# Opening weight split: the rounded high part of unit 1 moves from the scalar engine to GpSimd

A Trainium2 kernel in raw Bass, reviewed for correctness before it was run.

## The reference

~~~python
import math
import jax, jax.numpy as jnp
from jax import lax
import numpy as np
D_MODEL = 1024
BATCH = 1
SEQ = 256
DEPTH = 2
N_MIXERS = 2
N_CONV_LAYERS = (DEPTH + 1) // 2
N_SSD_LAYERS = DEPTH // 2
RMS_EPS = 1e-6
FFN_RESIDUAL_WEIGHT = 0.5
D_FF = 2816
SC_WIDTH = 3
SSD_EXPAND = 2
D_INNER = SSD_EXPAND * D_MODEL
SSD_HEAD_DIM = 64
SSD_HEADS = D_INNER // SSD_HEAD_DIM
SSD_GROUPS = 8
SSD_HPG = SSD_HEADS // SSD_GROUPS
D_STATE = 128
SSD_CONV_WIDTH = 4
SSD_CONV_DIM = D_INNER + 2 * SSD_GROUPS * D_STATE
SSD_IN_DIM = D_INNER + SSD_CONV_DIM + SSD_HEADS
SSD_CHUNK = 128
N_MEM = 256
XA_HEADS = 4
XA_HEAD_DIM = D_MODEL // XA_HEADS
kernel_name = "hybrid_shortconv_ssd_macaron_memxattn"
def _rmsnorm(x, g):
    xf = x.astype(jnp.float32)
    y = xf * lax.rsqrt(jnp.mean(xf * xf, axis=-1, keepdims=True) + RMS_EPS)
    return (y * g.astype(jnp.float32)).astype(x.dtype)
def _swiglu(h, w_gate_up, w_down):
    g, u = jnp.split(h @ w_gate_up, 2, axis=-1)
    return (jax.nn.silu(g) * u) @ w_down
def _causal_depthwise_conv(x, kernel):
    k = kernel.shape[0]
    return lax.conv_general_dilated(
        x, kernel[:, None, :].astype(x.dtype), window_strides=(1,),
        padding=[(k - 1, 0)], dimension_numbers=("NWC", "WIO", "NWC"),
        feature_group_count=x.shape[-1])
def _short_conv_mixer(h, w_in, kernel, w_out):
    b_gate, c_gate, v = jnp.split(h @ w_in, 3, axis=-1)
    return (b_gate * _causal_depthwise_conv(c_gate * v, kernel)) @ w_out
def _segsum_exp(a_cum):
    q = a_cum.shape[-1]
    diff = a_cum[..., :, None] - a_cum[..., None, :]
    mask = jnp.tril(jnp.ones((q, q), dtype=bool))
    return jnp.exp(jnp.where(mask, diff, -jnp.inf))
def _ssd_mixer(h, w_in, conv_kernel, conv_bias, dt_bias, a_log, d_skip, gate_norm, w_out):
    f32 = jnp.float32
    bsz, seq, _ = h.shape
    nc = seq // SSD_CHUNK
    z, xbc, dt = jnp.split(h @ w_in, [D_INNER, D_INNER + SSD_CONV_DIM], axis=-1)
    xbc = jax.nn.silu(_causal_depthwise_conv(xbc, conv_kernel) + conv_bias)
    xs, bm, cm = jnp.split(xbc, [D_INNER, D_INNER + SSD_GROUPS * D_STATE], axis=-1)
    dt = jax.nn.softplus(dt.astype(f32) + dt_bias.astype(f32))
    a = -jnp.exp(a_log.astype(f32))
    da = (dt * a).reshape(bsz, nc, SSD_CHUNK, SSD_GROUPS, SSD_HPG)
    da = da.transpose(0, 3, 4, 1, 2)
    a_cum = jnp.cumsum(da, axis=-1)
    x = xs.astype(f32).reshape(bsz, nc, SSD_CHUNK, SSD_GROUPS, SSD_HPG, SSD_HEAD_DIM)
    xdt = x * dt.reshape(bsz, nc, SSD_CHUNK, SSD_GROUPS, SSD_HPG)[..., None]
    bm = bm.astype(f32).reshape(bsz, nc, SSD_CHUNK, SSD_GROUPS, D_STATE)
    cm = cm.astype(f32).reshape(bsz, nc, SSD_CHUNK, SSD_GROUPS, D_STATE)
    decay = _segsum_exp(a_cum)
    cb = jnp.einsum("bclgn,bcsgn->bgcls", cm, bm)
    y_diag = jnp.einsum("bgcls,bgrcls,bcsgrp->bclgrp", cb, decay, xdt)
    decay_states = jnp.exp(a_cum[..., -1:] - a_cum)
    states = jnp.einsum("bcsgn,bgrcs,bcsgrp->bcgrpn", bm, decay_states, xdt)
    chunk_decay = jnp.exp(a_cum[..., -1])
    def step(prev, inp):
        st, dec = inp
        return prev * dec[..., None, None] + st, prev
    init = jnp.zeros((bsz, SSD_GROUPS, SSD_HPG, SSD_HEAD_DIM, D_STATE), f32)
    _, prev_states = lax.scan(step, init, (jnp.moveaxis(states, 1, 0),
                                           jnp.moveaxis(chunk_decay, -1, 0)))
    y_off = jnp.einsum("bclgn,cbgrpn,bgrcl->bclgrp", cm, prev_states, jnp.exp(a_cum))
    y = y_diag + y_off + x * d_skip.astype(f32).reshape(SSD_GROUPS, SSD_HPG)[:, :, None]
    y = y.reshape(bsz, seq, D_INNER) * jax.nn.silu(z.astype(f32))
    yg = y.reshape(bsz, seq, SSD_GROUPS, D_INNER // SSD_GROUPS)
    yg = yg * lax.rsqrt(jnp.mean(yg * yg, axis=-1, keepdims=True) + RMS_EPS)
    y = yg.reshape(bsz, seq, D_INNER) * gate_norm.astype(f32)
    return y.astype(h.dtype) @ w_out
def _memory_cross_attn(h, mem_n, w_q, w_kv, w_o):
    f32 = jnp.float32
    bsz, seq, _ = h.shape
    q = (h @ w_q).reshape(bsz, seq, XA_HEADS, XA_HEAD_DIM)
    k, v = jnp.split(mem_n @ w_kv, 2, axis=-1)
    k = k.reshape(bsz, N_MEM, XA_HEADS, XA_HEAD_DIM)
    v = v.reshape(bsz, N_MEM, XA_HEADS, XA_HEAD_DIM)
    s = jnp.einsum("bshd,bmhd->bhsm", q.astype(f32), k.astype(f32)) * (XA_HEAD_DIM ** -0.5)
    p = jax.nn.softmax(s, axis=-1)
    o = jnp.einsum("bhsm,bmhd->bshd", p, v.astype(f32)).reshape(bsz, seq, D_MODEL)
    return o.astype(h.dtype) @ w_o
def setup_inputs(seed: int = 0) -> dict:
    key = jax.random.key(seed)
    ks = iter(jax.random.split(key, 32))
    f32 = jnp.float32
    def nrm(shape, fan_in):
        return jax.random.normal(next(ks), shape, f32) * (fan_in ** -0.5)
    def gain(shape):
        return 1.0 + 0.02 * jax.random.normal(next(ks), shape, f32)
    x = jax.random.normal(next(ks), (BATCH, SEQ, D_MODEL), f32)
    mem = jax.random.normal(next(ks), (BATCH, N_MEM, D_MODEL), f32)
    ffn_norm = gain((DEPTH, 2, D_MODEL))
    ffn_w_gate_up = nrm((DEPTH, 2, D_MODEL, 2 * D_FF), D_MODEL)
    ffn_w_down = nrm((DEPTH, 2, D_FF, D_MODEL), D_FF)
    mix_norm = gain((DEPTH, D_MODEL))
    conv_w_in = nrm((N_CONV_LAYERS, D_MODEL, 3 * D_MODEL), D_MODEL)
    conv_kernel = nrm((N_CONV_LAYERS, SC_WIDTH, D_MODEL), SC_WIDTH)
    conv_w_out = nrm((N_CONV_LAYERS, D_MODEL, D_MODEL), D_MODEL)
    ssd_w_in = nrm((N_SSD_LAYERS, D_MODEL, SSD_IN_DIM), D_MODEL)
    ssd_conv_kernel = nrm((N_SSD_LAYERS, SSD_CONV_WIDTH, SSD_CONV_DIM), SSD_CONV_WIDTH)
    ssd_conv_bias = 0.02 * jax.random.normal(next(ks), (N_SSD_LAYERS, SSD_CONV_DIM), f32)
    dt0 = jnp.exp(jax.random.uniform(next(ks), (N_SSD_LAYERS, SSD_HEADS), f32)
                  * (math.log(0.1) - math.log(0.001)) + math.log(0.001))
    dt0 = jnp.maximum(dt0, 1e-4)
    ssd_dt_bias = dt0 + jnp.log(-jnp.expm1(-dt0))
    ssd_a_log = jnp.log(jax.random.uniform(next(ks), (N_SSD_LAYERS, SSD_HEADS), f32, 1.0, 16.0))
    ssd_d_skip = gain((N_SSD_LAYERS, SSD_HEADS))
    ssd_gate_norm = gain((N_SSD_LAYERS, D_INNER))
    ssd_w_out = nrm((N_SSD_LAYERS, D_INNER, D_MODEL), D_INNER)
    xa_norm = gain((DEPTH, D_MODEL))
    xa_mem_norm = gain((DEPTH, D_MODEL))
    xa_w_q = nrm((DEPTH, D_MODEL, D_MODEL), D_MODEL)
    xa_w_kv = nrm((DEPTH, D_MODEL, 2 * D_MODEL), D_MODEL)
    xa_w_o = nrm((DEPTH, D_MODEL, D_MODEL), D_MODEL)
    final_norm = gain((D_MODEL,))
    return {
        "x": x, "mem": mem,
        "ffn_norm": ffn_norm, "ffn_w_gate_up": ffn_w_gate_up, "ffn_w_down": ffn_w_down,
        "mix_norm": mix_norm,
        "conv_w_in": conv_w_in, "conv_kernel": conv_kernel, "conv_w_out": conv_w_out,
        "ssd_w_in": ssd_w_in, "ssd_conv_kernel": ssd_conv_kernel, "ssd_conv_bias": ssd_conv_bias,
        "ssd_dt_bias": ssd_dt_bias, "ssd_a_log": ssd_a_log, "ssd_d_skip": ssd_d_skip,
        "ssd_gate_norm": ssd_gate_norm, "ssd_w_out": ssd_w_out,
        "xa_norm": xa_norm, "xa_mem_norm": xa_mem_norm, "xa_w_q": xa_w_q,
        "xa_w_kv": xa_w_kv, "xa_w_o": xa_w_o,
        "final_norm": final_norm,
    }
def reference(x, mem, ffn_norm, ffn_w_gate_up, ffn_w_down, mix_norm,
              conv_w_in, conv_kernel, conv_w_out,
              ssd_w_in, ssd_conv_kernel, ssd_conv_bias, ssd_dt_bias, ssd_a_log,
              ssd_d_skip, ssd_gate_norm, ssd_w_out,
              xa_norm, xa_mem_norm, xa_w_q, xa_w_kv, xa_w_o, final_norm):
    for i in range(DEPTH):
        x = x + FFN_RESIDUAL_WEIGHT * _swiglu(_rmsnorm(x, ffn_norm[i, 0]),
                                              ffn_w_gate_up[i, 0], ffn_w_down[i, 0])
        h = _rmsnorm(x, mix_norm[i])
        j = i // N_MIXERS
        if i % N_MIXERS == 0:
            y = _short_conv_mixer(h, conv_w_in[j], conv_kernel[j], conv_w_out[j])
        else:
            y = _ssd_mixer(h, ssd_w_in[j], ssd_conv_kernel[j], ssd_conv_bias[j],
                           ssd_dt_bias[j], ssd_a_log[j], ssd_d_skip[j],
                           ssd_gate_norm[j], ssd_w_out[j])
        x = x + y
        x = x + _memory_cross_attn(_rmsnorm(x, xa_norm[i]), _rmsnorm(mem, xa_mem_norm[i]),
                                   xa_w_q[i], xa_w_kv[i], xa_w_o[i])
        x = x + FFN_RESIDUAL_WEIGHT * _swiglu(_rmsnorm(x, ffn_norm[i, 1]),
                                              ffn_w_gate_up[i, 1], ffn_w_down[i, 1])
    return _rmsnorm(x, final_norm)
_drawn_inputs = setup_inputs
def setup_inputs(seed=0):
    import zlib
    import numpy as np
    out = dict(_drawn_inputs(seed))
    spreads = {}
    factors = {'ffn_norm': 3.138,
     'ssd_conv_bias': 3.611,
     'ssd_d_skip': 8.0,
     'ssd_gate_norm': 4.805,
     'xa_norm': 8.0,
     'xa_mem_norm': 8.0,
     'final_norm': 2.825}
    for name, (base, spread) in spreads.items():
        noise = np.random.default_rng([zlib.crc32(name.encode()), seed]).standard_normal(out[name].shape)
        drawn = base * np.exp(spread * noise) if base else spread * noise
        out[name] = __import__('jax').numpy.asarray(drawn.astype(out[name].dtype))
    for name, factor in factors.items():
        out[name] = (out[name] * factor).astype(out[name].dtype)
    return out
~~~

## The kernel before

This version passed the check below.

Parts that the change does not touch are left out, as marked.

~~~python
from contextlib import ExitStack
import numpy as np
import concourse.bass as bass
from concourse import mybir
F32 = mybir.dt.float32
F32R = mybir.dt.float32r
ALU = mybir.AluOpType
ACT = mybir.ActivationFunctionType
AX = mybir.AxisListType
P = 128
SEQ = 256
D_MODEL = 1024
KT = D_MODEL // P
D_FF = 2816
FT = D_FF // P
N_MEM = 256
HEADS = 4
HEAD_W = D_MODEL // HEADS
GROUPS = 8
HPG = 4
HD = 64
SSD_HEADS = GROUPS * HPG
CHUNK = 128
D_INNER = SSD_HEADS * HD
IT = D_INNER // P
GW = D_INNER // GROUPS
EPS = 1e-6
UNIT_W = KT * P
DOWN_W = FT // 2 * P
SLOTS = 4
AHEAD = 3
HALF_W = UNIT_W // 2
X_CHUNKS = [(0, 1), (1, 2), (2, 4), (4, 6), (6, 8)]
N_NORMS = 11
C_GAIN = 0
C_EYE = C_GAIN + N_NORMS * KT
C_CONVK = C_EYE + P
C_SSDK = C_CONVK + KT * 3
C_SSDB = C_SSDK + 32 * 4
C_GATE = C_SSDB + 32
C_DTB = C_GATE + IT
C_ALOG = C_DTB + SSD_HEADS
C_DSKIP = C_ALOG + SSD_HEADS
C_TRI = C_DSKIP + SSD_HEADS
C_ALL = C_TRI + P
NORM_MIX0, NORM_XA0, NORM_MIX1, NORM_XA1, NORM_FINAL, NORM_MEM = 1, 2, 5, 6, 8, 9
PHASES = [
    ("gu0", 44, UNIT_W), ("down0", 16, DOWN_W), ("conv_in", 24, UNIT_W), ("conv_out", 8, UNIT_W),
    ("q0", 8, UNIT_W), ("k0", 8, UNIT_W), ("v0", 8, UNIT_W), ("o0", 8, UNIT_W),
    ("gu1", 44, UNIT_W), ("down1", 16, DOWN_W), ("gu2", 44, UNIT_W), ("down2", 16, DOWN_W),
    ("dt", 1, UNIT_W), ("z", 16, UNIT_W), ("xbc", 32, UNIT_W), ("ssd_out", 16, UNIT_W),
    ("q1", 8, UNIT_W), ("k1", 8, UNIT_W), ("v1", 8, UNIT_W), ("o1", 8, UNIT_W),
    ("gu3", 44, UNIT_W), ("down3", 16, DOWN_W),
]
LAST_NORM = 8
# ... lines 56 to 65 left out
def trunk(nc, x_t, mem_t, small, w_gu, w_down, w_conv_in, w_conv_out, w_z, w_xbc, w_dt, w_ssd_out,
# ... lines 67 to 71 left out
    with ExitStack() as ctx:
        def sb(name, shape, dt=F32):
            return ctx.enter_context(nc.sbuf_tensor(name, shape, dt))
# ... lines 75 to 79 left out
        def sem(name):
            return ctx.enter_context(nc.semaphore(name))
# ... lines 82 to 85 left out
        a_hi, a_lo, a_lo_at = a[:, 0], a[:, 1], a_hi_at + 4 * FT * SEQ
        raw = sb("raw", [P, SLOTS, DOWN_W])
        w_hi, w_hi_at = zip(*(sb_at(f"w_hi{s}", [P, DOWN_W], F32R) for s in range(SLOTS)))
        w_lo, w_lo_at = zip(*(sb_at(f"w_lo{s}", [P, DOWN_W], F32R) for s in range(SLOTS)))
        mark = nc.sbuf_base
# ... lines 91 to 105 left out
        probs_all = nc.alloc_sbuf_tensor_at("probs", [P, HEADS, 2, N_MEM], F32, offset=at[0])
        probs = [probs_all[:, h] for h in range(HEADS)]
        m = over("m", [P, 2 * HPG * CHUNK])
        rows = over("rows", [P, SEQ])
        cb = over("cb", [P, SEQ])
        assert at[0] <= nc.sbuf_base
        cst = sb("cst", [P, C_ALL])
        ones = sb("ones", [P, P])
        ssq, sq = sb("ssq", [P, SEQ]), [sb(f"sq{i}", [P, SEQ]) for i in range(3)]
        rms, rms_k, rms_mem = sb("rms", [P, SEQ]), sb("rms_k", [P, SEQ]), sb("rms_mem", [P, SEQ])
        t1_all, t2_all, gate_all = (sb(n, [P, 2, SEQ]) for n in ("t1", "t2", "gate"))
        t1, t2, gate = ([t[:, i] for i in range(2)] for t in (t1_all, t2_all, gate_all))
        padded = sb("padded", [P, 4 + SEQ])
        acc = [sb(f"acc{i}", [P, SEQ]) for i in range(2)]
        corr = [sb(f"corr{i}", [P, SEQ]) for i in range(2)]
        pt_hi, pt_lo = a_hi[:, 16:18, :], a_lo[:, 16:18, :]
        tile = 4 * SEQ
        m = [m[:, :], f32_at("m1", 2 * HPG * CHUNK, a_hi_at + 16 * tile)]
        c_t = [f32_at(f"c_t{i}", SEQ, at_) for i, at_ in enumerate((a_hi_at + 20 * tile, a_hi_at + 21 * tile, a_lo_at + 20 * tile))]
        mx, neg_mx, tot, inv_tot = (sb(n, [P, 2]) for n in ("mx", "neg_mx", "tot", "inv_tot"))
        act_xbc = [raw[:, s, UNIT_W:UNIT_W + SEQ] for s in range(4)]
        b_nat = [f32_at(f"b_nat{i}", P, at_ + 4 * UNIT_W) for i, at_ in enumerate((w_hi_at[0], w_lo_at[0]))]
        state = f32_at("state", GW, w_hi_at[2] + 4 * UNIT_W)
        xn = sb("xn", [P, 2, GW])
        xd = sb("xd", [P, 2, GW])
        normed = [t[:, i] for t in (t1_all, t2_all, gate_all, xd) for i in range(2)]
        y_off, xs = t1
        y = [t2_all, sb("y1", [P, 2, GW])]
        sq_y, zs = sq[2], gate_all
        mem_sq, mem_ssq = acc
        var_y, rms_y, sum_y = (sb(n, [P, 2, 2]) for n in ("var_y", "rms_y", "sum_y"))
        rms_n, rms_mem_n, var_n, root_n = (sb(n, [P, 2]) for n in ("rms_n", "rms_mem_n", "var_n", "root_n"))
        root_y = sb("root_y", [P, 2, 2])
        H = SSD_HEADS
        d = {n: sb("dt_" + n, [P, 2, H]) for n in ("sp", "nacum")}
        for i, n in enumerate(("x", "abs", "e", "u", "ln", "c", "inv")):
            c0 = UNIT_W + SEQ + i % 2 * 2 * H
            d[n] = raw[:, i // 2, c0:c0 + 2 * H].rearrange("p (c h) -> p c h", c=2)
        a_exp, e_acum, dsd, rest = (sb(n, [P, H]) for n in ("a_exp", "e_acum", "dsd", "rest"))
        da = corr[1][:, :].rearrange("p (c h) -> p c h", c=2)
        tri = cst[:, C_TRI:C_TRI + P]
        bank = [ctx.enter_context(nc.psum_tensor(f"bank{i}", [P, 512], F32)) for i in range(8)]
        mem_in, gain_in, cst_in = sem("mem_in"), sem("gain_in"), sem("cst_in")
        x_in = {k0: sem(f"x_in{k0}") for k0, _ in X_CHUNKS}
        half_in = [sem(f"half_in{n}") for n in range(2)]
        hi_half, lo_half, eye_in = sem("hi_half"), sem("lo_half"), sem("eye_in")
        landed = [sem(f"landed{s}") for s in range(SLOTS)]
        hi_ready, lo_ready = sem("hi_ready"), sem("lo_ready")
        unit_done = sem("unit_done")
        evac = [sem(f"evac{b}") for b in range(4)]
        corr_ready, t_ready = sem("corr_ready"), sem("t_ready")
        silu_ready = sem("silu_ready")
        ahi_ready, a_ready = sem("ahi_ready"), sem("a_ready")
        x_ready = sem("x_ready")
        hhi_ready, h_ready = sem("hhi_ready"), sem("h_ready")
        sq_ready, ssq_step, mem_step = sem("sq_ready"), sem("ssq_step"), sem("mem_step")
        ss_done, rms_n_ready, spread_done, rms_ready = (sem(n) for n in ("ss_done", "rms_n_ready", "spread_done", "rms_ready"))
        ones_set, pads_set = sem("ones_set"), sem("pads_set")
        dve_step, act_step, pool_step = sem("dve_step"), sem("act_step"), sem("pool_step")
        mem_hi, mem_lo = sem("mem_hi"), sem("mem_lo")
        kv_hi, k_ready = sem("kv_hi"), sem("k_ready")
        scaled_ready = sem("scaled_ready")
        s_done, max_ready, exp_ready, probs_ready = sem("s_done"), sem("max_ready"), sem("exp_ready"), sem("probs_ready")
        pt_done, pthi_ready, pt_ready = sem("pt_done"), sem("pthi_ready"), sem("pt_ready")
        o_done, ohi_ready, o_ready = sem("o_done"), sem("ohi_ready"), sem("o_ready")
        dt_sum, dt_done, dt_x, dt_e, dt_u, dt_ln = (sem(n) for n in ("dt_sum", "dt_done", "dt_x", "dt_e", "dt_u", "dt_ln"))
        da_ready = sem("da_ready")
        acum_done, acum_ready, acum_exp, dsd_ready = sem("acum_done"), sem("acum_ready"), sem("acum_exp"), sem("dsd_ready")
        rows_ready, rows_out = sem("rows_ready"), sem("rows_out")
        spread_in = [sem(f"spread_in{g}") for g in range(GROUPS)]
        diff_ready, decay_ready = sem("diff_ready"), sem("decay_ready")
        normed_ready, nhi_ready, nh_ready = sem("normed_ready"), sem("nhi_ready"), sem("nh_ready")
        conv_begun, xbc_ready, y_added = (sem(n) for n in ("conv_begun", "xbc_ready", "y_added"))
        cb_done, cb_ready, bn_ready, m_ready = sem("cb_done"), sem("cb_ready"), sem("bn_ready"), sem("m_ready")
        xt_done, xn_ready, xd_ready, xs_ready = sem("xt_done"), sem("xn_ready"), sem("xd_ready"), sem("xs_ready")
        state_done, st_ready = sem("state_done"), sem("st_ready")
        yoff_ready, ysum_ready, rmsy_ready = sem("yoff_ready"), sem("ysum_ready"), sem("rmsy_ready")
        y_done, yo_done, zs_ready, y_ready, ysq_ready, yn_ready = (
            sem(n) for n in ("y_done", "yo_done", "zs_ready", "y_ready", "ysq_ready", "yn_ready"))
        yt_done, yhi_ready, yt_ready = sem("yt_done"), sem("yhi_ready"), sem("yt_ready")
        scaled, turned = sem("scaled"), sem("turned")
        var_ready, root_ready = sem("var_ready"), sem("root_ready")
        out_ready, out_ready_act, out_landed = sem("out_ready"), sem("out_ready_act"), sem("out_landed")
        def at_least(eng, s, value):
            if isinstance(value, int) and value <= 0:
                return
            eng.wait_ge(s, value)
        def gain(b, k):
            return cst[:, C_GAIN + b * KT + k:C_GAIN + b * KT + k + 1]
        def col(c0, i):
            return cst[:, c0 + i:c0 + i + 1]
        def bank_use(phase, t, banks=4):
            return t % banks, uses[phase][t % banks] + t // banks
        FFN_A = {0: 0, 1: FT + KT + KT, 2: 2 * FT + 2 * KT, 3: 3 * FT + 3 * KT}
        KV_PARTS = KT + 4
        CONV_SCALED, Q_SCALED = 0, KT - 1
        CONV_A, Q_A = FT, {0: FT + KT, 1: 3 * FT + 2 * KT}
        X_COUNT = {n: KT * i for i, n in enumerate(("down0", "conv_out", "down1", "down2", "down3"))}
# ... lines 204 to 211 left out
        OUT_NORM = {"down0": 1, "conv_out": 2, "o0": 3, "down1": 4, "down2": 5, "ssd_out": 6, "o1": 7, "down3": 8}
        SS_INDEX = {0: 0, "mem": 1, 1: 2, 2: 3, 3: 4, 4: 5, 5: 6, 6: 7, 7: 8, 8: 9}
# ... lines 214 to 217 left out
        LAST_TILE = ("down3", KT - 1)
# ... lines 219 to 223 left out
        FINAL_BANKS = ((2, 3), (5, 6))
        OUT_CHUNKS = ((0, 256), (256, 512), (512, 1024))
        def final_source(t, c0, c1):
            return bank[FINAL_BANKS[t][c0 // 512]][:, c0 % 512:c0 % 512 + c1 - c0]
        H_FIRST = [KT * b for b in range(LAST_NORM)]
        H_NORMED = 8
        PAIRS = GROUPS * HPG // 2
        SPREAD_FIRST = 9
        def decays_by(s):
            return min(PAIRS, max(0, 2 * (s - 5)))
        SSD_UNITS = 4 * GROUPS + KT
        SSD_STEPS = SSD_UNITS + 2
        LATE, LAST_ROOT = 5, 7
        TAIL = {"y": {7: 35}, "zs": {7: 36}, "state": {7: 36}, "y_add": {7: 36}, "yo": {6: 34, 7: 36}, "yoff": {6: 35, 7: 37},
                "square": {6: 36, 7: 38}, "root": {6: 37, 7: 38}, "yn": {5: 35, 6: 37, 7: 38}, "yt": {5: 35, 6: 38, 7: 39}, "a_rest": {5: 36, 6: 39, 7: 40}}
        STEADY = {"cb": 4, "xt": 5, "b_nat": 5, "m0": 5, "m1": 6, "xn": 6, "y": 9, "zs": 9, "state": 10, "y_add": 10, "yo": 11,
# ... lines 240 to 248 left out
        def _(sp):
            def load(n, src, i=0):
                at_least(sp, lo_ready, n - SLOTS + 1 + SLOTS * i)
                sp.dma_start(raw[:, n % SLOTS, 0:width[n]], src).then_inc(landed[n % SLOTS], 16)
            def load_x(k0, k1):
                sp.dma_start(x[:, k0:k1, :], x_t[:, k0:k1, :]).then_inc(x_in[k0], 16)
            def load_start(w):
                load_x(0, 1)
                load_x(1, 2)
                load_x(2, 4)
                sp.dma_start(raw[:, 1, 0:HALF_W], w[1][:, 0:HALF_W]).then_inc(half_in[1], 16)
                load_x(4, 6)
                load_x(6, 8)
                sp.dma_start(raw[:, 1, HALF_W:UNIT_W], w[1][:, HALF_W:UNIT_W]).then_inc(landed[1], 16)
                sp.wait_ge(x_in[2], 16)
                for n in range(2, SLOTS):
# ... lines 265 to 316 left out
        def _(act):
            def copy(out, in_, scale=1.0):
                return nc.scalar.activation(out, in_, ACT.Copy, scale=scale)
            def split(n, i=0):
                if n >= n_units:
                    return
                s = n % SLOTS
                act.wait_ge(landed[s], 16 * (n // SLOTS + 1) + 16 * i)
                at_least(act, unit_done, n - SLOTS + 1 + SLOTS * i)
                copy(w_hi[s][:, 0:width[n]], raw[:, s, 0:width[n]]).then_inc(hi_ready, 1)
            def norm(b):
                act.wait_ge(spread_done, SS_INDEX[b] + 1)
# ... lines 329 to 623 left out
                        nc.scalar.activation(zs[:, :, :], z[:, :, g * GW:g * GW + GW], ACT.Silu).then_inc(zs_ready, 1)
                    if ("square", t) in due:
                        g = due["square", t]
                        act.wait_ge(y_ready, g + 1)
                        at_least(act, rmsy_ready, g - 1)
                        for c in range(2):
                            if g or c:
                                act.wait_ge(ysq_ready, 2 * g + c)
                            nc.scalar.activation(sq_y[:, :], y[g % 2][:, c, :], ACT.Square,
                                                 accum_out=sum_y[:, g % 2, c:c + 1]).then_inc(ysq_ready, 1)
                for k in range(KT):
                    split(nx + SSD_UNITS + k + AHEAD)
                    act.wait_ge(*x_signal("ssd_out", k))
                    new_h(OUT_NORM["ssd_out"], k)
                    square(OUT_NORM["ssd_out"], k)
            def silu_xbc(G, q):
                b, use = bank_use("xbc", q)
                act.wait_ge(evac[b], use + G + 1)
                if q == 0:
                    at_least(act, cb_done, 2 * G)
                elif q == 1:
                    at_least(act, yo_done, G - 2)
                else:
                    at_least(act, xt_done, G)
                out = c_t[G % 3] if q == 1 else act_xbc[q]
                nc.scalar.activation(out, acc[q % 2][:, :], ACT.Silu).then_inc(xbc_ready, 1)
            nc.scalar.dma_start(cst[:, 0:C_EYE], small[:, 0:C_EYE]).then_inc(gain_in, 16)
            nc.scalar.dma_start(raw[:, 0, 0:HALF_W], w_gu[0][0][:, 0:HALF_W]).then_inc(half_in[0], 16)
            act.wait_ge(ones_set, 1)
            copy(corr[0][:, 0:P], ones[:, :])
            nc.scalar.dma_start(raw[:, 0, HALF_W:UNIT_W], w_gu[0][0][:, HALF_W:UNIT_W]).then_inc(landed[0], 16)
            def half_split(n, part):
                if part == 0:
                    act.wait_ge(half_in[n], 16)
                    copy(w_hi[n][:, 0:HALF_W], raw[:, n, 0:HALF_W]).then_inc(hi_half, 1)
                else:
                    act.wait_ge(landed[n], 16)
                    copy(w_hi[n][:, HALF_W:UNIT_W], raw[:, n, HALF_W:UNIT_W]).then_inc(hi_ready, 1)
            act.wait_ge(gain_in, 16)
            for k in range(KT):
                if k in x_in:
                    act.wait_ge(x_in[k], 16)
                new_h(0, k)
                if k in (0, 1):
                    half_split(0, k)
                if k in (3, 5):
                    half_split(1, (k - 3) // 2)
            split(2)
            for k in range(3):
                square(0, k)
            split(3)
            square(0, 3)
            ffn(0)
            conv()
            act.wait_ge(cst_in, 16)
            attention(0)
            ffn(1)
            ffn(2)
            ssd()
            attention(1)
            ffn(3)
            act.wait_ge(var_ready, 1)
            nc.scalar.activation(root_n[:, :], var_n[:, :], ACT.Sqrt).then_inc(root_ready, 1)
            act.wait_ge(rms_n_ready, SS_INDEX[NORM_FINAL] + 1)
            act.wait_ge(turned, 1)
            for c0, c1 in OUT_CHUNKS:
                copy(final[:, 1, c0:c1], final_source(1, c0, c1), rms_n[:, 1:2]).then_inc(out_ready_act, 1)
            act.wait_ge(out_ready_act, len(OUT_CHUNKS))
            c0, c1 = OUT_CHUNKS[-1]
            nc.scalar.dma_start(out_t[:, 1, c0:c1], final[:, 1, c0:c1]).then_inc(out_landed, 16)
        @block.vector
        def _(dve):
            chain = [0]
            def step(ins):
                chain[0] += 1
                ins.then_inc(dve_step, 1)
                dve.wait_ge(dve_step, chain[0])
            def tt(out, a, b, op=ALU.mult):
                return nc.vector.tensor_tensor(out, a, b, op)
            def stt(out, a, scalar, b, op0=ALU.mult, op1=ALU.mult):
                return nc.vector.scalar_tensor_tensor(out=out, in0=a, scalar=scalar, in1=b, op0=op0, op1=op1)
            def rest_of(lo, value, hi):
                return tt(lo, value, hi.bitcast(F32), ALU.subtract)
            def split(n, i=0):
                if n >= n_units:
                    return
                s = n % SLOTS
                dve.wait_ge(hi_ready, n + 1 + SLOTS * i)
                rest_of(w_lo[s][:, 0:width[n]], raw[:, s, 0:width[n]], w_hi[s][:, 0:width[n]]).then_inc(lo_ready, 1)
            def new_h(b, k):
                dve.wait_ge(hhi_ready, H_FIRST[b] + k + 1)
                stt(h_lo[:, k, :], x[:, k, :], gain(b, k), h_hi[:, k, :].bitcast(F32), op1=ALU.subtract).then_inc(h_ready, 1)
# ... lines 716 to 1006 left out
            def diffs(j):
                g, r0 = j // 2, j % 2 * 2
                dve.wait_ge(spread_in[g], 16)
                for r in range(r0, r0 + 2):
                    hd = g * HPG + r
                    for c in range(2):
                        part = decay[:, g, c, r * P:r * P + P]
                        ins = nc.vector.tensor_scalar(part, part, d["nacum"][:, c, hd:hd + 1], 0.0, ALU.add, ALU.min)
                ins.then_inc(diff_ready, 1)
            def normed_y(g):
# ... lines 1017 to 1081 left out
                        o = acc[t % 2]
                        for w in range(3):
                            late = 3 - w
                            ins = stt(o[:, late:SEQ], bank[q][:, 0:SEQ - late], col(C_SSDK, 4 * t + w), o[:, late:SEQ], op1=ALU.add)
                            if w < 2:
                                step(ins)
                            else:
                                ins.then_inc(evac[q], 1)
                    if t < SSD_UNITS and q == 3:
                        split(nx + t + AHEAD)
                    if ("y_add", t) in due:
                        g = due["y_add", t]
                        dve.wait_ge(xd_ready, g + 1)
                        at_least(dve, yt_done, g - 1)
                        dve.wait_ge(y_done, g + 1)
                        tt(y[g % 2][:, :, :], bank[7][:, :].rearrange("p (a n) -> p a n", a=2), xd[:, :, :], ALU.add).then_inc(y_added, 1)
                    g = G - 1
                    if 0 <= g < GROUPS:
                        if q == 1:
                            dve.wait_ge(bn_ready, g + 1)
                            at_least(dve, m_ready, 2 * g)
                            tt(cb[:, :].rearrange("p (c n) -> p c n", c=2), bank[6][:, 0:SEQ].rearrange("p (c n) -> p c n", c=2),
                               tri.unsqueeze(1).broadcast_to((P, 2, P))).then_inc(cb_ready, 1)
                            dve.wait_ge(cb_ready, g + 1)
                        if q in (1, 2):
                            c = q - 1
                            dve.wait_ge(decay_ready, 2 * g + 2)
                            at_least(dve, y_done, g - 1)
                            tt(m[g % 2][:, c * 512:c * 512 + 512].rearrange("p (r n) -> p r n", r=HPG),
                               decay[:, g, c, :].rearrange("p (r n) -> p r n", r=HPG),
                               cb[:, c * P:c * P + P].unsqueeze(1).broadcast_to((P, HPG, P))).then_inc(m_ready, 1)
                        if q == 2:
                            dve.wait_ge(xn_ready, g + 1)
                            at_least(dve, state_done, g)
                            tt(xs.rearrange("p (r n) -> p r n", r=HPG),
                               xn[:, 0, :].rearrange("p (r n) -> p r n", r=HPG), heads_over(dsd, g)).then_inc(xs_ready, 1)
                for k in range(KT):
                    dve.wait_ge(unit_done, nx + SSD_UNITS + k + 1)
                    b, use = bank_use("ssd_out", k)
                    tt(x[:, k, :], bank[b][:, k // 4 * SEQ:k // 4 * SEQ + SEQ], x[:, k, :], ALU.add).then_inc(evac[b], 1)
                    split(nx + SSD_UNITS + k + AHEAD)
                    new_h(OUT_NORM["ssd_out"], k)
            nc.vector.memset(ones[:, :], 1.0).then_inc(ones_set, 1)
            step(nc.vector.memset(padded[:, 0:4], 0.0))
            def half_split(n, part):
                if part == 0:
                    dve.wait_ge(hi_half, n + 1)
                    rest_of(w_lo[n][:, 0:HALF_W], raw[:, n, 0:HALF_W], w_hi[n][:, 0:HALF_W]).then_inc(lo_half, 1)
                else:
                    dve.wait_ge(hi_ready, n + 1)
                    rest_of(w_lo[n][:, HALF_W:UNIT_W], raw[:, n, HALF_W:UNIT_W], w_hi[n][:, HALF_W:UNIT_W]).then_inc(lo_ready, 1)
            dve.wait_ge(gain_in, 16)
            for k in range(KT):
                if k in x_in:
                    dve.wait_ge(x_in[k], 16)
                new_h(0, k)
                if k in (0, 1):
                    half_split(0, k)
                if k in (3, 5):
                    half_split(1, (k - 3) // 2)
            split(2)
            ffn(0)
            dve.wait_ge(cst_in, 16)
            conv()
            attention(0)
            ffn(1)
            ffn(2)
            ssd()
            attention(1)
            ffn(3)
            norm_final()
            dve.wait_ge(rms_n_ready, SS_INDEX[NORM_FINAL] + 1)
            dve.wait_ge(turned, 1)
            for c0, c1 in OUT_CHUNKS:
                nc.vector.tensor_scalar(final[:, 0, c0:c1], final_source(0, c0, c1), rms_n[:, 0:1], None, ALU.mult).then_inc(out_ready, 1)
        @block.gpsimd
        def _(pool):
            steps = [0]
            chain = [0]
            def add_squares(b):
                for k in range(1, adds(b) + 1):
                    pool.wait_ge(sq_ready, KT * b + k + 1)
                    if k > 1:
                        pool.wait_ge(ssq_step, adds_ahead(b) + k - 1)
                    first_term = sq[0] if k == 1 else ssq
                    nc.gpsimd.tensor_tensor(ssq[:, :], first_term[:, :], sq[k % 3][:, :], ALU.add).then_inc(ssq_step, 1)
            def mem_square(i):
                pool.wait_ge(mem_step, 2 * i)
                src = mem[:, bass.ds(i - 1, 1), :].rearrange("p a n -> p (a n)")
                nc.gpsimd.tensor_tensor(mem_sq[:, :], src, src, ALU.mult).then_inc(mem_step, 1)
                pool.wait_ge(mem_step, 2 * i + 1)
                nc.gpsimd.tensor_tensor(mem_ssq[:, :], mem_ssq[:, :], mem_sq[:, :], ALU.add).then_inc(mem_step, 1)
            def a_part(j, count, src):
                pool.wait_ge(ahi_ready, count + 1)
                nc.gpsimd.tensor_tensor(j(a_lo), src, j(a_hi).bitcast(F32), ALU.subtract).then_inc(a_ready, 1)
            def ffn(f):
                for j in range(2):
                    a_part(lambda t, j=j: t[:, j, :], FFN_A[f] + j, t2[j][:, :])
                if f == 0:
                    pool.wait_ge(mem_in, 64)
                    nc.gpsimd.memset(mem_ssq[:, :], 0.0).then_inc(mem_step, 1)
                    nc.gpsimd.memset(mem_sq[:, :], 0.0).then_inc(mem_step, 1)
                for lo, hi in ((1, KT + 1), (KT + 1, FT // 2)):
                    with pool.Fori(lo, hi) as i:
                        for q in range(2):
                            a_part(lambda t, q=q: t[:, bass.ds(2 * i + q, 1), :].rearrange("p a n -> p (a n)"),
                                   FFN_A[f] + 2 * i + q, t2[q][:, :])
                        if f == 0 and lo == 1:
                            mem_square(i)
                project_out(f"down{f}")
            def project_out(phase):
                add_squares(OUT_NORM[phase])
            def attention(layer):
                for k in range(KT):
                    a_part(lambda t, k=k: t[:, KT + k, :], Q_A[layer] + k, t2[k % 2][:, :])
                project_out(f"o{layer}")
            def inverse_root_y(g):
                def step(ins, done=pool_step):
                    ins.then_inc(done, 1)
                    if done is pool_step:
                        chain[0] += 1
                        pool.wait_ge(pool_step, chain[0])
                r, v, w = (t[:, g % 2, :] for t in (rms_y, var_y, root_y))
                step(nc.gpsimd.tensor_scalar(v, sum_y[:, g % 2, :], 1.0 / GW, EPS, ALU.mult, ALU.add))
                step(nc.gpsimd.tensor_scalar(r.bitcast(mybir.dt.int32), v.bitcast(mybir.dt.int32), -0.5, float(0x5f3759df), ALU.mult, ALU.add))
                for i in range(3):
                    step(nc.gpsimd.tensor_tensor(w, v, r, ALU.mult))
                    step(nc.gpsimd.tensor_tensor(w, w, r, ALU.mult))
                    step(nc.gpsimd.tensor_scalar(w, w, -0.5, 1.5, ALU.mult, ALU.add))
                    step(nc.gpsimd.tensor_tensor(r, w, r, ALU.mult), rmsy_ready if i == 2 else pool_step)
            def ssd():
                for k in range(KT):
                    pool.wait_ge(nhi_ready, k + 1)
                    nc.gpsimd.tensor_tensor(a_lo[:, H_NORMED + k, :], normed[k], a_hi[:, H_NORMED + k, :].bitcast(F32), ALU.subtract).then_inc(nh_ready, 1)
                for t in range(SSD_STEPS):
                    if ("yoff", t) in due and due["yoff", t] < LATE:
                        g = due["yoff", t]
                        pool.wait_ge(yoff_ready, g + 1)
                        pool.wait_ge(y_added, g + 1)
                        nc.gpsimd.tensor_tensor(y[g % 2][:, 1, :], y[g % 2][:, 1, :], y_off, ALU.add).then_inc(ysum_ready, 1)
                        pool.wait_ge(ysum_ready, g + 1)
                        pool.wait_ge(zs_ready, g + 1)
                        nc.gpsimd.tensor_tensor(y[g % 2][:, :, :], y[g % 2][:, :, :], zs[:, :, :], ALU.mult).then_inc(y_ready, 1)
                    if ("root", t) in due and due["root", t] < LAST_ROOT:
                        g = due["root", t]
                        pool.wait_ge(ysq_ready, 2 * g + 2)
                        at_least(pool, yn_ready, 2 * (g - 1))
                        inverse_root_y(g)
                project_out("ssd_out")
            add_squares(0)
            ffn(0)
            for k in range(KT):
                a_part(lambda t, k=k: t[:, k, :], CONV_A + k, t2[k % 2][:, :])
            project_out("conv_out")
            attention(0)
            ffn(1)
            ffn(2)
            ssd()
            attention(1)
            ffn(3)
        @block.tensor
        def _(pe):
            def mm(out, lhs, rhs, start, stop, check=False):
                return nc.tensor.matmul(out, lhs, rhs, start=start, stop=stop, skip_group_check=check)
            def three(out, lh, ll, rh, rl, start, stop, check=False):
                mm(out, lh, rh, start, False, check)
                mm(out, lh, rl, False, False, check)
                return mm(out, ll, rh, False, stop, check)
            def pairs(out, s, r, ks, k0, start, stop, ready=None):
                for k in ks:
                    if ready:
                        pe.wait_ge(*ready(k))
                    mm(out[:, :], w_hi[s][:, k * P:k * P + P], r[:, :, k0 + k, :], start and k == ks[0], False)
                for k in ks:
                    ins = mm(out[:, SEQ:], w_lo[s][:, k * P:k * P + P], r[:, 0, k0 + k, :], False, stop and k == ks[-1])
                return ins
            def half(out, k):
                return out[:, k // 4 * SEQ:k // 4 * SEQ + SEQ]
            def unit(n, out, blocks, k0, r, start, stop, i=0, ready=None, check=False, part=None):
                s = n % SLOTS
                pe.wait_ge(lo_ready, n + 1 + SLOTS * i)
                for k in part or range(blocks):
                    if ready:
                        pe.wait_ge(ready[0], ready[1] + k0 + k + 1)
                    w = slice(k * P, k * P + P)
                    ins = three(out[:, 0:SEQ], w_hi[s][:, w], w_lo[s][:, w], r[:, 0, k0 + k, :], r[:, 1, k0 + k, :],
                                start and k == 0, stop and k == blocks - 1, check)
                if k == blocks - 1:
                    ins.then_inc(unit_done, 1)
            def pair_unit(n, out, blocks, k0, r, start, stop, i=0, ready=None, part=None):
                pe.wait_ge(lo_ready, n + 1 + SLOTS * i)
                ks = part or range(blocks)
                ins = pairs(out, n % SLOTS, r, ks, k0, start and ks[0] == 0, stop and ks[-1] == blocks - 1,
                            ready and (lambda k: (ready[0], ready[1] + k0 + k + 1)))
                if ks[-1] == blocks - 1:
                    ins.then_inc(unit_done, 1)
            def half_units():
                for t, part in ((0, range(4)), (1, range(4)), (0, range(4, 6)), (1, range(4, 6)), (0, range(6, KT)), (1, range(6, KT))):
                    if part[0] == 0:
                        pe.wait_ge(lo_half, t + 1)
                    else:
                        pe.wait_ge(lo_ready, t + 1)
                    ins = pairs(bank[t], t, h, part, 0, part[0] == 0, part[-1] == KT - 1, lambda k: (h_ready, k + 1))
                    if part[-1] == KT - 1:
                        ins.then_inc(unit_done, 1)
            def opening(one_unit, name, b):
                if b == 0:
# ... lines 1289 to 1298 left out
                    return
                for part in (range(KT - 1), range(KT - 1, KT)):
                    for t in range(2):
                        out = free(name, t) if part[0] == 0 else bank[t]
                        one_unit(first[name] + t, out, KT, 0, h, True, True, ready=(h_ready, H_FIRST[b]), part=part)
                norm_sums(b)
                one_unit(first[name] + 2, free(name, 2), KT, 0, h, True, True)
                norm_spread(b)
                one_unit(first[name] + 3, free(name, 3), KT, 0, h, True, True)
            def norm_sums(b):
# ... lines 1309 to 1312 left out
                else:
                    pe.wait_ge(ssq_step, adds_ahead(b + 1))
                    terms = [ssq] if adds(b) == KT - 1 else [ssq, sq[(KT - 1) % 3]]
                for i, term in enumerate(terms):
                    if i == 1:
# ... lines 1318 to 1434 left out
            def output_tile(layer, t, k0, k1):
# ... lines 1436 to 1439 left out
                for k in range(k0, k1):
                    if t == 0 and k % 2 == 0:
                        pe.wait_ge(o_ready, HEADS * layer + k // 2 + 1)
                    w = slice(k * P, k * P + P)
                    ins = three(bank[t % 4][:, 0:SEQ], w_hi[n % SLOTS][:, w], w_lo[n % SLOTS][:, w], a[:, 0, k, :], a[:, 1, k, :],
                                k == 0, k == KT - 1)
                if k1 == KT:
                    ins.then_inc(unit_done, 1)
            def wait_v(layer, c):
                for mt in range(2):
                    vb, use = bank_use(f"v{layer}", 2 * c + mt)
                    pe.wait_ge(evac[vb], use + 1)
            def wide_unit(n, outs, k0, l_hi, l_lo, start, stop, ready=None, part=range(2)):
                s = n % SLOTS
                pe.wait_ge(lo_ready, n + 1)
                for k in part:
                    if ready:
                        pe.wait_ge(ready[0], ready[1] + k0 + k + 1)
                    w = slice(k * 512, k * 512 + 512)
                    for t in range(2):
                        lt = slice(t * P, t * P + P)
                        ins = three(outs[t][:, :], l_hi[:, k0 + k, lt], l_lo[:, k0 + k, lt], w_hi[s][:, w], w_lo[s][:, w],
                                    start and k == 0, stop and k == 1)
                if k == 1:
                    ins.then_inc(unit_done, 1)
            def second_halves(ks, part):
                for k in ks:
                    out = bank[k] if k < 4 else free("ssd_out", k)
                    unit(first["xbc"] + SSD_UNITS + k, half(out, k), KT, KT, a, False, True,
                         ready=(yt_ready, 0) if k == 0 else None, check=True, part=part)
            def ssd():
                nd, nz = first["dt"], first["z"]
                h_now = (h_ready, H_FIRST[NORM_MIX1])
                pair_unit(nd, bank[7], KT, 0, h, True, True, ready=h_now, part=range(KT - 1))
                for s in range(16):
                    c, u = divmod(s, 4)
                    if u == 0:
                        outs = [free("z", 2 * c + t) for t in range(2)]
                    if s == 0:
                        wide_unit(nz, outs, 0, h_hi, h_lo, True, False, part=range(1))
                        pair_unit(nd, bank[7], KT, 0, h, True, True, ready=h_now, part=range(KT - 1, KT))
                        wide_unit(nz, outs, 0, h_hi, h_lo, True, False, part=range(1, 2))
                        norm_sums(NORM_MIX1)
                    else:
# ... lines 1484 to 1602 left out
def kernel(**inputs):
# ... lines 1604 to 1624 left out
    arrays = {
# ... lines 1626 to 1634 left out
        "w_dt": _units(np.tile(ssd_in[:, D_INNER + 4096:], (1, P // SSD_HEADS))),
# ... lines 1636 to 1643 left out
    args = [nc.dram_tensor(k, v.shape, F32, kind="ExternalInput").ap() for k, v in arrays.items()]
    out = nc.dram_tensor("out_t", (P, 2, D_MODEL), F32, kind="ExternalOutput").ap()
    rows_d = nc.dram_tensor("rows_d", (2, SSD_HEADS, CHUNK), F32, kind="Internal").ap()
# ... lines 1647 to 1650 left out
~~~

## The change

At the start of the kernel the scalar engine rounds the first weight units to F32R while it also produces the first activations. The change gives unit 1 to the idle GpSimd engine, which copies `raw[:, 1]` into `w_hi[1]` in two halves as each half lands. A new semaphore, `pool_half`, tells the vector engine when each half can be subtracted. One small GpSimd instruction adds unit 1's count to `hi_ready`, so that all later waits of the form `n + 1` keep their numbers.

~~~diff
--- before.py
+++ after.py
@@ -147,8 +147,9 @@
         bank = [ctx.enter_context(nc.psum_tensor(f"bank{i}", [P, 512], F32)) for i in range(8)]
         mem_in, gain_in, cst_in = sem("mem_in"), sem("gain_in"), sem("cst_in")
         x_in = {k0: sem(f"x_in{k0}") for k0, _ in X_CHUNKS}
         half_in = [sem(f"half_in{n}") for n in range(2)]
+        pool_half = sem("pool_half")
         hi_half, lo_half, eye_in = sem("hi_half"), sem("lo_half"), sem("eye_in")
         landed = [sem(f"landed{s}") for s in range(SLOTS)]
         hi_ready, lo_ready = sem("hi_ready"), sem("lo_ready")
         unit_done = sem("unit_done")
@@ -665,10 +666,8 @@
                     act.wait_ge(x_in[k], 16)
                 new_h(0, k)
                 if k in (0, 1):
                     half_split(0, k)
-                if k in (3, 5):
-                    half_split(1, (k - 3) // 2)
             split(2)
             for k in range(3):
                 square(0, k)
             split(3)
@@ -1123,13 +1122,15 @@
                     new_h(OUT_NORM["ssd_out"], k)
             nc.vector.memset(ones[:, :], 1.0).then_inc(ones_set, 1)
             step(nc.vector.memset(padded[:, 0:4], 0.0))
             def half_split(n, part):
+                if n == 1:
+                    dve.wait_ge(pool_half, part + 1)
                 if part == 0:
-                    dve.wait_ge(hi_half, n + 1)
+                    dve.wait_ge(hi_half, 1)
                     rest_of(w_lo[n][:, 0:HALF_W], raw[:, n, 0:HALF_W], w_hi[n][:, 0:HALF_W]).then_inc(lo_half, 1)
                 else:
-                    dve.wait_ge(hi_ready, n + 1)
+                    dve.wait_ge(hi_ready, 1)
                     rest_of(w_lo[n][:, HALF_W:UNIT_W], raw[:, n, HALF_W:UNIT_W], w_hi[n][:, HALF_W:UNIT_W]).then_inc(lo_ready, 1)
             dve.wait_ge(gain_in, 16)
             for k in range(KT):
                 if k in x_in:
@@ -1227,8 +1228,14 @@
                         pool.wait_ge(ysq_ready, 2 * g + 2)
                         at_least(pool, yn_ready, 2 * (g - 1))
                         inverse_root_y(g)
                 project_out("ssd_out")
+            pool.wait_ge(half_in[1], 16)
+            nc.gpsimd.tensor_copy(w_hi[1][:, 0:HALF_W], raw[:, 1, 0:HALF_W]).then_inc(pool_half, 1)
+            pool.wait_ge(landed[1], 16)
+            nc.gpsimd.tensor_copy(w_hi[1][:, HALF_W:UNIT_W], raw[:, 1, HALF_W:UNIT_W]).then_inc(pool_half, 1)
+            pool.wait_ge(pool_half, 2)
+            nc.gpsimd.memset(ssq[:, 0:1], 0.0).then_inc(hi_ready, 1)
             add_squares(0)
             ffn(0)
             for k in range(KT):
                 a_part(lambda t, k=k: t[:, k, :], CONV_A + k, t2[k % 2][:, :])
~~~

## The check

The check is the build for the chip, then a run in the instruction-level simulator with its race detector on. The run must end, and the outputs must be finite and agree with the reference within bounds. The ways it can end:

A. it passes
B. a data race: two accesses to the same memory (SBUF, PSUM or DRAM) that nothing orders, a PSUM bank conflict among them
C. a semaphore race: a wait that different increments can meet, or an increment or clear that is not ordered with a wait and can change what the wait sees
D. deadlock or hang: instructions wait on each other for ever, whether the build finds the cycle, the simulator stops, or the run times out
E. NaN or inf turns up in an output or on the way
F. wrong values: finite, but they differ from the reference by more than the check allows
G. a read of memory that was never written or still holds another tile's data, or an access out of bounds
H. the build refuses the kernel: no space, an operand or instruction that the hardware rules do not allow, or a check of the builder such as low-precision accumulation
I. the chip stops the program with an error

## The review, before the run

**`hi_ready` (highest risk).** Before the change only the scalar engine raised it: unit 0, 1, 2, 3 in program order, so a value of n+1 meant that unit n was done. Now `half_split(0, 1)`, `split(2)` and `split(3)` on ACT raise it, and GpSimd raises it through `memset(ssq[:, 0:1], 0.0).then_inc(hi_ready, 1)`.

GpSimd's increment needs only `half_in[1]`, `landed[1]` and its own `pool_half`. The two DMAs behind them are issued by SP with no wait on ACT or DVE. Nothing orders this increment against ACT's first one.

The vector engine's unit 0, part 1 waits `dve.wait_ge(hi_ready, 1)` and then reads `w_hi[0][:, HALF_W:UNIT_W]`. Two unordered increments can meet that wait.
- If ACT comes first, the value is 1 and columns 512 to 1023 are written.
- If GpSimd comes first, the value is also 1. ACT may still be in `new_h(0, 1)` or waiting on `landed[0]`, and those columns are unwritten. `hi_half >= 1` covers only columns 0 to 511.

The likely timing favours ACT, because unit 0's second half is requested early on ACT's queue while unit 1's second half follows all x chunks on SP. That is timing, not an order.

The wait in `split(2)` for `hi_ready >= 3` is ambiguous too: {ACT 0, GpSimd, ACT 2} or {ACT 0, ACT 2, ACT 3}. The vector engine has seen `pool_half >= 2`, but the memset that raises `hi_ready` runs after that. The data is safe here, since GpSimd adds at most one and so ACT has finished unit 2. The same argument covers later n. Only the wait for 1 is unsafe in substance.

The rest of the file keeps one producer per counter where engines run freely, as with `out_ready` and `out_ready_act`.

**`ssq[:, 0:1]`.** The memset writes it, then `add_squares(0)` overwrites all of `ssq` after `sq_ready >= 2`. ACT raises `sq_ready` without depending on the memset, and GpSimd does not wait on the memset. This is an unguarded same-engine write after write. Each Q7 core serves its own partitions in sequence (the Trainium skill, "GPSIMD Engine Reference"), so the result should be right. The base code does guard such a case: ACT waits `ysq_ready` before it rewrites the scratch `sq_y`. A strict detector may object here, but later than at `hi_ready`.

**`w_hi[1]`.** GpSimd writes both halves, and DVE reads them after `pool_half >= part + 1`. PE reads after `lo_half >= 2` and `lo_ready >= 2`, which follow the DVE reads. ACT rewrites it at unit 5 after `unit_done >= 2`. Safe.

**`raw[:, 1]`.** GpSimd reads after `half_in[1]` and `landed[1]`. SP's reload for unit 5 needs `lo_ready >= 2`, which DVE reaches only after `pool_half >= 2`. Safe.

**`hi_half`, `lo_half`, `lo_ready`.** `hi_half` now reaches 1 and both waits ask for 1. `lo_half` reaches 2 and `lo_ready` counts 1, 2, 3 from DVE alone. Safe.

**Deadlock.** GpSimd waits first on two SP loads that have no dependency on it. DVE's `half_split(1, ·)` needs only GpSimd and ACT's unit 0. `hi_ready` still reaches 4 after the first four units. No cycle.

**Build and numerics.** Both copies are SBUF to SBUF with equal [128, 512] shapes. GpSimd already writes F32R tiles in `a_part`. DVE subtracts the actual stored high part, so the split stays consistent. No PSUM operand is involved.

**Least trust.** `dve.wait_ge(hi_ready, 1)` for unit 0, now that GpSimd raises the same semaphore independently.

A 15%, B 16%, C 62%, D 1%, E 1%, F 2%, G 1%, H 2%, I 0%.

Forecast: C

## The result

The version failed with a semaphore race.

~~~text
SemaphoreRace: Pool (I-5982) increments semaphore 118:hi_ready from 1 to 2 and is not ordered after DVE (I-3342)'s wait for it >= 1, which can be met by Activation (I-955) (incremented it to 1) and also by this update: on hardware the wait may pass after either.
~~~

## The repair

A later version passed the same check. Against the failing version:

~~~diff
--- before.py
+++ after.py
@@ -653,26 +653,27 @@
             act.wait_ge(ones_set, 1)
             copy(corr[0][:, 0:P], ones[:, :])
             nc.scalar.dma_start(raw[:, 0, HALF_W:UNIT_W], w_gu[0][0][:, HALF_W:UNIT_W]).then_inc(landed[0], 16)
             def half_split(n, part):
                 if part == 0:
                     act.wait_ge(half_in[n], 16)
                     copy(w_hi[n][:, 0:HALF_W], raw[:, n, 0:HALF_W]).then_inc(hi_half, 1)
                 else:
                     act.wait_ge(landed[n], 16)
-                    copy(w_hi[n][:, HALF_W:UNIT_W], raw[:, n, HALF_W:UNIT_W]).then_inc(hi_ready, 1)
+                    copy(w_hi[n][:, HALF_W:UNIT_W], raw[:, n, HALF_W:UNIT_W]).then_inc(hi_half, 1)
             act.wait_ge(gain_in, 16)
             for k in range(KT):
                 if k in x_in:
                     act.wait_ge(x_in[k], 16)
                 new_h(0, k)
                 if k in (0, 1):
                     half_split(0, k)
+            act.wait_ge(hi_ready, 2)
             split(2)
             for k in range(3):
                 square(0, k)
             split(3)
             square(0, 3)
             ffn(0)
             conv()
             act.wait_ge(cst_in, 16)
             attention(0)
@@ -1117,25 +1118,22 @@
                 for k in range(KT):
                     dve.wait_ge(unit_done, nx + SSD_UNITS + k + 1)
                     b, use = bank_use("ssd_out", k)
                     tt(x[:, k, :], bank[b][:, k // 4 * SEQ:k // 4 * SEQ + SEQ], x[:, k, :], ALU.add).then_inc(evac[b], 1)
                     split(nx + SSD_UNITS + k + AHEAD)
                     new_h(OUT_NORM["ssd_out"], k)
             nc.vector.memset(ones[:, :], 1.0).then_inc(ones_set, 1)
             step(nc.vector.memset(padded[:, 0:4], 0.0))
             def half_split(n, part):
-                if n == 1:
-                    dve.wait_ge(pool_half, part + 1)
+                dve.wait_ge(pool_half if n == 1 else hi_half, part + 1)
                 if part == 0:
-                    dve.wait_ge(hi_half, 1)
                     rest_of(w_lo[n][:, 0:HALF_W], raw[:, n, 0:HALF_W], w_hi[n][:, 0:HALF_W]).then_inc(lo_half, 1)
                 else:
-                    dve.wait_ge(hi_ready, 1)
                     rest_of(w_lo[n][:, HALF_W:UNIT_W], raw[:, n, HALF_W:UNIT_W], w_hi[n][:, HALF_W:UNIT_W]).then_inc(lo_ready, 1)
             dve.wait_ge(gain_in, 16)
             for k in range(KT):
                 if k in x_in:
                     dve.wait_ge(x_in[k], 16)
                 new_h(0, k)
                 if k in (0, 1):
                     half_split(0, k)
                 if k in (3, 5):
@@ -1228,19 +1226,21 @@
                         pool.wait_ge(ysq_ready, 2 * g + 2)
                         at_least(pool, yn_ready, 2 * (g - 1))
                         inverse_root_y(g)
                 project_out("ssd_out")
             pool.wait_ge(half_in[1], 16)
             nc.gpsimd.tensor_copy(w_hi[1][:, 0:HALF_W], raw[:, 1, 0:HALF_W]).then_inc(pool_half, 1)
             pool.wait_ge(landed[1], 16)
             nc.gpsimd.tensor_copy(w_hi[1][:, HALF_W:UNIT_W], raw[:, 1, HALF_W:UNIT_W]).then_inc(pool_half, 1)
             pool.wait_ge(pool_half, 2)
-            nc.gpsimd.memset(ssq[:, 0:1], 0.0).then_inc(hi_ready, 1)
+            pool.wait_ge(hi_half, 2)
+            for n in range(2):
+                nc.gpsimd.memset(ssq[:, n:n + 1], 0.0).then_inc(hi_ready, 1)
             add_squares(0)
             ffn(0)
             for k in range(KT):
                 a_part(lambda t, k=k: t[:, k, :], CONV_A + k, t2[k % 2][:, :])
             project_out("conv_out")
             attention(0)
             ffn(1)
             ffn(2)
             ssd()
~~~

## Which parts matter

Each of these was run through the same check:

- the repair without its part at lines 1126 to 1132 (from `if n == 1:`) of the failing version: passed the check
- only the part of the repair at lines 662 to 662 (from `copy(w_hi[n][:, HALF_W:UNIT_W], raw[:, n, HALF_W:UNIT_W]).then_inc(hi_`) of the failing version: failed with a data race ("RaceCondition: Single-core race (core 0) / READ(raw) without proper synchronization with prior op WRITE(raw) that updates landed0 to 16, but this READ only waited on landed0 >= 0. The prior op is SDMA packets on HWDGE queue of Activation (qActDynamicHW) engines 0,1,2,3,4,5,6,7,8,9,10,11,12,13,14,15 (#2 on engine 0). / Prior Instruction I-946 : ACT DMACopy out=[dt.float32@raw_set+512:[[5632, 128], [1, 512]]] in=[dt.float32@w_gu_set+512:[[1024, 128], [1, 512]]] queue=qActDynamicHW mode=Copy oob_is_err=True cce_op=AluOpType.bypass single_packet=False ant_dg")
- only the part of the repair at lines 1126 to 1132 (from `if n == 1:`) of the failing version: failed with a data race ("RaceCondition: Single-core race (core 0) / WRITE(ssq) without proper synchronization with prior op WRITE(ssq) which is Pool instruction #7, but this WRITE is only synchronized with Pool instructions through #6. / Prior Instruction I-5980 :  PL Memset wait:S[pool_half]>=2 out=[dt.float32@ssq_set:[[256, 128], [1, 1]]] mode=Const constant=0  update:S[hi_ready]++1")
- only the part of the repair at lines 1237 to 1237 (from `nc.gpsimd.memset(ssq[:, 0:1], 0.0).then_inc(hi_ready, 1)`) of the failing version: deadlocked ("DeadlockException: Deadlock detected! / simulate(): machine quiescent with 57 timeline(s) still parked — deadlock: /   core 0 I-13135: parked on DeviceAcquire { device: Engine { engine: Pool, component: WAIT_STAGE }, role: OTHER, parts: DeviceParts { mask: 65535, mode: 0 } }")
- the repair without its part at lines 662 to 662 (from `copy(w_hi[n][:, HALF_W:UNIT_W], raw[:, n, HALF_W:UNIT_W]).then_inc(hi_`) of the failing version: deadlocked ("DeadlockException: Deadlock detected! / simulate(): machine quiescent with 23 timeline(s) still parked — deadlock: /   core 0 I-13134: parked on DeviceAcquire { device: Engine { engine: Pool, component: WAIT_STAGE }, role: OTHER, parts: DeviceParts { mask: 65535, mode: 0 } }")
- the repair without its part at lines 670 to 670 (from `split(2)`) of the failing version: failed with a semaphore race ("SemaphoreRace: Activation (I-971) increments semaphore 118:hi_ready from 3 to 4 and is not ordered after DVE (I-3363)'s wait for it >= 3, which can be met by Pool (I-5981) (incremented it to 1), Pool (I-5982) (incremented it to 2) and also by Pool (I-5981) (incremented it to 1) and this update: on hardware the wait may pass after either.")

## Why

**The fault.** Before the change only ACT raised `hi_ready`, for units 0, 1, 2 and 3 in program order, so a value of n + 1 meant that unit n's high part was written. The change removes ACT's unit 1 copy and lets GpSimd supply that count: `nc.gpsimd.memset(ssq[:, 0:1], 0.0).then_inc(hi_ready, 1)`. Before this line GpSimd waits for `half_in[1]`, `landed[1]` and its own `pool_half`, and for nothing from ACT.

In the opening loop DVE runs `half_split(0, 1)` at k = 1 and waits `dve.wait_ge(hi_ready, 1)`. It then reads columns 512 to 1023 of `w_hi[0]` and `raw[:, 0]`. ACT's second half of unit 0 can bring the count to 1, and so can GpSimd's memset.

In the simulated run ACT came first: I-955 took `hi_ready` to 1 and Pool I-5982 took it from 1 to 2. Nothing orders the Pool update after DVE's wait, so on hardware either could satisfy it. The message does not say which of the two DVE waits for 1 is I-3342. The one in `half_split(0, 1)` is first in code order and is the one whose data GpSimd does not vouch for.

**A second ambiguous wait.** DVE's `split(2)` waits for 3. In the failing version ACT's units 0, 2 and 3 could reach 3 without GpSimd. The unit 2 data would still be ready, since GpSimd adds at most one.

**A third weakness.** The memset and the first add of `add_squares(0)` both write `ssq`, on one engine, with no semaphore ordering the second after the first. The run with only the DVE part keeps the failing ACT and GpSimd lines and reports exactly this WRITE/WRITE pair. It was latent behind the semaphore race.

**What the repair does.**
- Line 662: ACT's second half of unit 0 raises `hi_half`, which now counts 1 and 2 from ACT alone.
- Line 1237: GpSimd waits `hi_half` for 2 and `pool_half` for 2, then raises `hi_ready` twice. Values 1 and 2 now come from one engine, after both units are written. The two memsets write different columns of `ssq`.
- Line 670: `act.wait_ge(hi_ready, 2)` puts ACT's counts for units 2 and 3 after GpSimd's two. Without it the check reports a semaphore race on the wait for 3. ACT's squares also follow this wait, which by inference orders the memsets before `add_squares(0)`. No run isolates that.
- Lines 1126 to 1132: not needed, since the repair passes without them. They let DVE take unit 0 from ACT's own count without going through GpSimd.

Lines 662, 670 and 1237 work together.
- Line 662 alone leaves GpSimd as the only engine that can bring the count to 1 early. The check then reports a read of `raw` that waited only on `landed0 >= 0`. That read must be DVE's, since ACT's waits for 16.
- Line 1237 alone deadlocks. GpSimd waits for `hi_half` 2 ahead of its memsets, and ACT raises `hi_half` once, at k = 0.
- The repair without line 662 deadlocks for the same reason; there ACT also stands at its wait for `hi_ready` 2.

This is a cure and not only silence: each value of `hi_ready` now has one possible history.

**Not settled.** Line 670 alone and the repair without line 1237 were not run. By count, the second would leave `hi_ready` at 1 under ACT's wait for 2.

## On a chip

It could do harm: if unit 1 lands and is copied before ACT finishes unit 0's second half, DVE can form the second half of `w_lo[0]` from unwritten data and PE may start on it, which can give wrong values with no error. This rests on the code and on the Trainium skill's page "Trainium Architecture — The Big Picture", by which engines run in parallel and synchronise only through semaphores. In the simulated run ACT came first, and no run shows how often a chip would order it otherwise.

## The review in hindsight

The review was right, and the deciding step is "Nothing orders this increment against ACT's first one." It listed what GpSimd's increment waits for, found nothing from ACT in it, and paired that with the wait for 1. It named the same semaphore, wait value and two producers as the tool message, and refused to accept the likely timing as an order.

Two side findings have support in later runs. The wait for 3 was called ambiguous with safe data, and the repair without line 670, where GpSimd raises the count twice, fails on a wait for 3; the failing version's own wait for 3 was not reported. The `ssq` rewrite was named as something a strict detector may object to, "but later than at `hi_ready`"; the run with only the DVE part reports it.

One sentence is too broad: "The rest of the file keeps one producer per counter where engines run freely" covers much code that was left out, and the pair `out_ready` and `out_ready_act` alone does not prove it. The forecast did not depend on it.

## What to carry to other kernels

When work moves to another engine, check every semaphore whose count used to come from one engine in program order. For each wait value, list all sets of increments that can reach it; if two sets exist, the wait is ambiguous. A semaphore for each engine, or a producer that waits for the count before its own, can remove that; list the sets again afterwards. A memset used just to carry an increment is itself a write, so check what orders it before the next access to its target, on the same engine too. A new wait on a counter must be matched by as many increments, or it deadlocks as the partial repairs did.
